# Four-layer hybrid sequence trunk with product-key expert retrieval

A Trainium2 kernel in Tile, and a series of changes to it. Each change is traced through the code, then its result is given.

The kernel runs 256 tokens, in two blocks of 128, through four layers whose mixers are `hgrn`, `fox`, `ssd` and `hgrn`; each is followed by a product-key search that gathers expert rows into seven `GB` slots. Python generators interleave the side work of one stage (projections, mixer, queries) with the expert work of the stage before it, and the order in which they trace instructions is the order from which dependencies and semaphores are derived. Weights come as numbered units: `loads` issues their DMAs into a ring of three, into kept space, or into borrowed `homes` in the arena, and `half` uses them up in order. The first pass, while `lone[0]` is true, transposes the raw residual times the norm weights into `xT` and applies each token's inverse root from `rts` only after the projections. Matmul results pass through PSUM pools `ps`, `pj` and `acc`, and evacuations put in `deferred` are traced by `flush` at the end of each slot.

## The inputs

The reference program's inputs, by name, type and shape:

~~~text
x: float32 [1, 256, 1024]
norm_mix: float32 [4, 1024]
norm_ffn: float32 [4, 1024]
norm_final: float32 [1024]
hgrn_lb_logits: float32 [4, 1024]
hgrn_w_in: float32 [2, 1024, 4096]
hgrn_gnorm: float32 [2, 128]
hgrn_w_out: float32 [2, 1024, 1024]
fox_w_in: float32 [1, 1024, 3088]
fox_b_f: float32 [1, 16]
fox_w_out: float32 [1, 1024, 1024]
ssm_w_in: float32 [1, 1024, 6176]
ssm_conv_w: float32 [1, 4, 4096]
ssm_conv_b: float32 [1, 4096]
ssm_dt_bias: float32 [1, 32]
ssm_a_log: float32 [1, 32]
ssm_d: float32 [1, 32]
ssm_gnorm: float32 [1, 2048]
ssm_w_out: float32 [1, 2048, 1024]
peer_w_q: float32 [4, 1024, 2048]
peer_keys: float32 [4, 8, 2, 128, 128]
peer_u: float32 [4, 16384, 1024]
peer_v: float32 [4, 16384, 1024]
~~~

## The kernel

This version passes the check below. Parts that the changes do not touch are left out, as marked.

~~~python
from contextlib import ExitStack
from itertools import chain
import numpy as np
import concourse.bass as bass
import concourse.tile as tile
from concourse import mybir
from concourse._compat import with_exitstack
F32 = mybir.dt.float32
I32 = mybir.dt.int32
U32 = mybir.dt.uint32
U8 = mybir.dt.uint8
AF = mybir.ActivationFunctionType
OP = mybir.AluOpType
AX = mybir.AxisListType
P = 128
T = 256
D = 1024
DC = D // P
DEPTH = 4
EPS = 1e-6
UNIT = 2048
HALF = UNIT // 2
TOPK = 16
NQ = TOPK // 2
NGB = 7
NRAW = 3
MIX = 10464
STAGES = 2 * DEPTH
KEEP = (1, 4, 7, 10)
FREE = {"hg": 0, "fox": 64 + 8 * T + 2 * D, "ssd": 352 + 4 * D + 96}
SPACE = 7 * D + P
KIND = ("hg", "fox", "ssd", "hg")
SIDE = (43.3, 34.6, 37.5, 100, 100, 38.6, 38.4, 1.8)
SPAN = 56
CONST = {}
def _constants():
    p = np.arange(P)[:, None]
    f = np.arange(P)[None, :]
    chunk_f = f // 32
    tri = (p <= f)
    tri256 = (p <= np.arange(256)[None, :])
    mid = chunk_f * 32 + 15
    rb = []
    rb.append(tri.astype(np.float32))
    rb.append(tri.astype(np.float32) - (p <= mid))
    cols = np.concatenate([np.arange(0, 32), np.arange(64, 96)])[None, :]
    rb.append(((p > cols) & (p < (cols // 32 + 1) * 32)).astype(np.float32))
    cols = np.arange(0, 64)[None, :]
    rb.append(((p > cols) & (p < 64)).astype(np.float32))
    cols = np.concatenate([np.arange(32, 64), np.arange(96, 128)])[None, :]
    rb.append(((p <= cols) & (p >= (cols // 32) * 32)).astype(np.float32))
    cols = np.arange(64, 128)[None, :]
    rb.append(((p <= cols) & (p >= 64)).astype(np.float32))
    parts = [
        ("tri256", tri256),
        ("neg256", np.concatenate([np.zeros((P, P)), np.where(tri.T, 0.0, -1e30)], axis=1)),
        ("after", (p > f)),
        ("rb", np.concatenate(rb, axis=1)),
        ("iota", np.broadcast_to(np.arange(TOPK)[None, :], (P, TOPK))),
        ("mean128", np.full((P, P), 1.0 / 128)),
    ]
    off, arrs = 0, []
    for name, a in parts:
        a = np.ascontiguousarray(a.astype(np.float32))
        CONST[name] = (off, a.shape[1])
        off += a.shape[1]
        arrs.append(a)
    return np.ascontiguousarray(np.concatenate(arrs, axis=1))
# ... lines 69 to 78 left out
def _cols(v):
    return np.ascontiguousarray(v.reshape(-1, P).T)
def _rows(v):
    r = np.zeros((P, 32), np.float32)
    r[:, :v.shape[0]] = v[None]
    return r
PARAMS = {}
UNITS = {}
# ... lines 87 to 92 left out
    def cols(w, *cuts):
        return np.concatenate([w[:, c * 512:(c + 1) * 512] for c in cuts], axis=1)
# ... lines 95 to 102 left out
    def small(m):
        m = np.concatenate([m, np.zeros((m.shape[0], 32 - m.shape[1]), m.dtype)], axis=1)
        return np.ascontiguousarray(m.reshape(DC, P, 32).transpose(1, 0, 2)).reshape(P, DC * 32)
# ... lines 106 to 127 left out
def trunk(ctx: ExitStack, tc: tile.TileContext, d: dict, out: bass.AP):
    nc = tc.nc
    SB = bass.MemoryType.PSUM
    cpool = ctx.enter_context(tc.tile_pool(name="c", bufs=1))
    rawp = ctx.enter_context(tc.tile_pool(name="raw", bufs=NRAW))
    wk2 = ctx.enter_context(tc.tile_pool(name="wk2", bufs=2))
    psp = ctx.enter_context(tc.tile_pool(name="ps", bufs=4, space=SB))
    pjp = ctx.enter_context(tc.tile_pool(name="pj", bufs=2, space=SB))
    accp = ctx.enter_context(tc.tile_pool(name="acc", bufs=2, space=SB))
# ... lines 137 to 139 left out
    cst = cpool.tile([P, ncst], F32, name="cst")
    par = cpool.tile([P, npar], F32, name="par")
    fst = cpool.tile([P, P + 8 * 2 * DEPTH], F32, name="fst")
    sizes = (("h", 2 * D), ("xT", D), ("XR", 2 * D), ("keys", UNIT), ("SS", 2048), ("mix", MIX), ("kept", len(KEEP) * UNIT),
             ("gb", NGB * 2 * D))
    arena = cpool.tile([P, sum(n for _, n in sizes)], F32, name="arena")
# ... lines 146 to 151 left out
    XR = at_["XR"].rearrange("p (g n) -> p g n", g=2)
    keys = at_["keys"].rearrange("p (g k) -> p g k", g=16)
    SS = at_["SS"].rearrange("p (h c k) -> p h c k", h=8, c=2)
    GB = [at_["gb"][:, i * 2 * D:(i + 1) * 2 * D] for i in range(NGB)]
# ... lines 156 to 158 left out
        def __getattr__(self, name):
            def f(o, *a, **k):
                dve[0] += 0.17 + 0.00102 * max([o.free_size()] + [i.free_size() for i in a if hasattr(i, "free_size")])
                return getattr(nc.vector, name)(o, *a, **k)
            return f
# ... lines 164 to 168 left out
    def act(o, i, f, **k):
        if f not in ghosts:
            table[0] = f
        nc.scalar.activation(o, i, f, **k)
    def C(name):
        o, n = CONST[name]
        return cst[:, o:o + n]
    def PR(name):
        o, n = PARAMS[name]
        return par[:, o:o + n]
# ... lines 179 to 181 left out
    eps = cpool.tile([P, 1], F32, name="eps")
    spare = cpool.tile([P, 1], F32, name="spare")
    rts = [cpool.tile([P, 6], F32, name="rts%d" % i) for i in range(2)]
    trimask = cpool.tile([P, 4, P], U8, name="trimask")
    m64 = cpool.tile([P, 64], F32, name="m64")
    pe = [0.0]
    def mm(o, w, m, start, stop):
        pe[0] += max(0.27, 0.0017 * m.free_size())
        nc.tensor.matmul(o, w, m, start=start, stop=stop)
    def turn(o, i):
        pe[0] += 0.27
        nc.tensor.transpose(o, i, ident)
    top = [0]
    lone = [True]
    def al(n):
        o = top[0]
        top[0] += n
        assert top[0] <= MIX, top[0]
        return mix[:, o:o + n]
    def bank():
        return psp.tile([P, 512], F32, name="ps")
# ... lines 203 to 218 left out
    def loads():
        while order:
            u = order[-1]
            if u == "rest":
                nc.sync.dma_start(cst, d["const"])
                nc.sync.dma_start(par, d["par"])
            elif u in ("factors", "heads", "states"):
                if u not in over:
                    return
            elif u == "x":
                nc.sync.dma_start(h[:, 1], d["x"][1])
            elif u == "keys":
                nc.sync.dma_start(keys, d["keys"][0].rearrange("p (g k) -> p g k", g=16))
            else:
                nm, i = stream[u]
                keep = nm[0] != "w" and i in KEEP
                if keep:
                    k = KEEP.index(i) * UNIT
                    r = at_["kept"][:, k:k + UNIT]
                elif u in homes:
                    r = homes[u]
                elif pos[0] < NRAW:
                    pos[0] += 1
                    r = rawp.tile([P, UNIT], F32, name="raw")
                else:
                    return
                if u == 0:
                    for e in (slice(0, HALF), slice(HALF, UNIT)):
                        nc.sync.dma_start(r[:, e], d[nm][i][:, e])
                elif not keep or (nm, i) not in kept:
                    nc.sync.dma_start(r, d[nm][i])
                if keep:
                    kept.add((nm, i))
                raws[u] = r, keep or u in homes
            order.pop()
    def free(what):
        over.add(what)
        loads()
    def half(nm, use):
        u, k = divmod(pos[1], 2)
        assert stream[u][0] == nm, (stream[u], nm)
        use(raws[u][0].rearrange("p (k c n) -> p k c n", k=2, c=2)[:, k])
        pos[1] += 1
        if k:
            pos[0] -= not raws.pop(u)[1]
            loads()
    def project(nm, ub, names):
        for key in names:
            b = pjp.tile([P, 512], F32, name="pj")
            for k in range(4):
                def use(w):
                    for c in range(2):
                        mm(b, xT[:, 2 * k + c], w[:, c], 2 * k + c == 0, 2 * k + c == DC - 1)
                half(nm, use)
                if k == 3:
                    ub[key] = b
                yield
    def out_project(nm, yT, acc):
        n = len(yT)
        for g in range(n // 4):
            for e in range(2):
                if g == 0:
                    acc.append(pjp.tile([P, 512], F32, name="pj"))
                for k in range(2):
                    def use(w):
                        for c in range(2):
                            i = 4 * g + 2 * k + c
                            mm(acc[e], yT[i], w[:, c], i == 0, i == n - 1)
                    half(nm, use)
                    yield
    late = []
    deferred = []
    later = deferred.append
    def flush():
        fs = deferred[:]
        deferred.clear()
        for f in fs:
            f()
    def slot(*fs):
        for f in fs:
            f()
        yield
        flush()
        yield
    class Plan:
        def __init__(self):
            self.slots = {}
        def pe(self, n, f, *a):
            self.slots.setdefault(n, ([], []))[0].append(lambda: f(*a))
        def at(self, n, f, *a):
            self.slots.setdefault(n, ([], []))[1].append(lambda: f(*a))
        def halves(self, ns, gen):
            for n in ns:
                for _ in range(2):
                    self.pe(n, lambda: next(gen))
        def run(self, most):
            for n in range(max(self.slots) + 1):
# ... lines 316 to 324 left out
                yield from slot(lambda: deferred.extend(fs))
    def turned(src, use, n=4):
        b = bank().rearrange("p (c t) -> p c t", c=4)
        for c in range(n):
            turn(b[:, c], src[:, c * P:(c + 1) * P])
        later(lambda: use(b))
    def weighed(row, q, b):
        c = slice(4 * q, 4 * q + 4)
        tm(xT[:, c], b, weights[:, 8 * row + 4 * q:8 * row + 4 * q + 4].unsqueeze(2).to_broadcast([P, 4, P]), op=OP.mult)
    def half_turned(row, e):
        turned(h[:, 0, e * 512:(e + 1) * 512], lambda b: weighed(row, e, b))
    def half_squared(rt, e, xn):
        act(xn[:, e * 512:(e + 1) * 512], h[:, 0, e * 512:(e + 1) * 512], AF.Square, accum_out=rt[:, e:e + 1])
    def roots(rt):
        r = rt[:, 2:3]
        tm(r, rt[:, 0:1], rt[:, 1:2], op=OP.add)
        act(r, r, AF.Sqrt, scale=1.0 / D, bias=eps)
        vec.reciprocal(r, r)
    def normed(t, acc, row, xn, alone=False):
        st = wk2.tile([P, 4], F32, name="st")
        es = [slice(e * 512, (e + 1) * 512) for e in range(2)]
        r = st[:, 2:3]
        def add(e):
            tm(h[:, t, es[e]], acc[e], h[:, t, es[e]], op=OP.add)
        def square(e):
            act(xn[:, es[e]], h[:, t, es[e]], AF.Square, accum_out=st[:, e:e + 1])
        def root():
            tm(r, st[:, 0:1], st[:, 1:2], op=OP.add)
            act(r, r, AF.Sqrt, scale=1.0 / D, bias=eps)
        def scale():
            vec.reciprocal(r, r)
            for e in range(2):
                if last and t and e:
                    act(xn[:, es[e]], row[:, es[e]], AF.Copy, scale=r)
                elif last and t:
                    vec.tensor_scalar(xn[:, es[e]], row[:, es[e]], r, None, op0=OP.mult)
                elif last:
                    stt(xn[:, es[e]], h[:, t, es[e]], r, row[:, es[e]], op0=OP.mult, op1=OP.mult)
                if last:
                    nc.sync.dma_start(out[t * P:(t + 1) * P, es[e]], xn[:, es[e]])
                else:
                    vec.tensor_scalar(xn[:, es[e]], h[:, t, es[e]], r, None, op0=OP.mult)
        last = not isinstance(row, int)
        both = [lambda e=e: square(e) for e in range(2)]
        if acc is not None:
            adds = [lambda e=e: add(e) for e in range(2)]
            if alone:
                yield from slot(lambda: deferred.extend(adds))
            else:
                both = [adds[0], both[0], adds[1], both[1]]
                if last and t:
                    for e in range(2):
                        both.insert(2 + 3 * e, lambda e=e: tm(row[:, es[e]], h[:, t, es[e]], row[:, es[e]], op=OP.mult))
                if last and t:
                    both.insert(2, lambda: act(spare, eps, AF.Sqrt))
        yield from slot(lambda: deferred.extend(both))
        for f in (root, scale):
            yield from slot(lambda: later(f))
        if not last:
            yield from slot(*(lambda q=q: turned(xn[:, es[q]], lambda b: weighed(row, q, b)) for q in range(2)))
    def hgrn(l, t, carry):
        j = l // 3
        top[0] = 0
        K, LF, SG, V, KD = (al(D) for _ in range(5))
        QT = SG.rearrange("p (h t) -> p h t", h=8)
        S = al(D).rearrange("p (h v) -> p h v", h=8)
        AT = al(D).rearrange("p (h t) -> p h t", h=8)
        QE = KD.rearrange("p (h v) -> p h v", h=8)
        gn = al(P)
        mark = top[0]
        LB, OMLB = al(D), al(D)
# ... lines 396 to 398 left out
        EI = al(512).rearrange("p (h n) -> p h n", h=4)
        KM, QM, KX, QX = EI, E4[:, :, P:2 * P], E4[:, :, 2 * P:3 * P], E4[:, :, 3 * P:4 * P]
        TM = al(512)
        Y = [LF[:, q * 512:(q + 1) * 512] for q in range(2)]
        yT = K.rearrange("p (c t) -> p c t", c=8)
        ms = wk2.tile([P, 2, 4], F32, name="ms")
# ... lines 405 to 407 left out
        def bounds():
# ... lines 409 to 414 left out
            w = wk2.tile([P, 8, 8], F32, name="lbw", bufs=1)
# ... lines 416 to 422 left out
            for q in range(2):
# ... lines 424 to 427 left out
                act(OMLB[:, sl[q]], b, AF.Identity, scale=-1.0, bias=1.0)
        r, rq, rh = (rts[0][:, i:i + 1] for i in (2, 3, 4)) if lone[0] else (1.0, float(P) ** -0.5, 0.5)
        def forget(g):
            act(K[:, sl[g]], ub.pop("f%d" % g), AF.Sigmoid, scale=r)
        def bounded(g):
            if j:
                tm(K[:, sl[g]], K[:, sl[g]], OMLB[:, sl[g]], op=OP.mult)
                tm(K[:, sl[g]], K[:, sl[g]], LB[:, sl[g]], op=OP.add)
        def logs():
            act(LF, K, AF.Ln)
        def inputs():
            vec.tensor_scalar(K, K, -1.0, 1.0, op0=OP.mult, op1=OP.add)
        def decay_to_end(g):
            b = bank()
            mm(b, after, LF[:, sl[g]], True, True)
            later(lambda: act(KD[:, sl[g]], b, AF.Exp))
        def decayed(g):
            tm(KD[:, sl[g]], KD[:, sl[g]], K[:, sl[g]], op=OP.mult)
        def queries(g):
            act(TM, ub.pop("q%d" % g), AF.Copy, scale=rq)
        def queries_turn(g):
            turned(TM, lambda b: nc.scalar.copy(QT[:, 4 * g:4 * g + 4], b))
        def values(g):
            act(V[:, sl[g]], ub.pop("v%d" % g), AF.Copy, scale=r)
        def exponents(q, k):
            o = 0 if t else P
            b = bank()
            mm(b[:, o:], LF[:, (4 * q + k) * P:(4 * q + k + 1) * P], rb[:, o:], True, True)
            later(lambda: act(E4[:, k, o:], b[:, o:], AF.Exp))
            later(lambda: act(EI[:, k], b[:, P:2 * P], AF.Exp, scale=-1.0))
        def keys_turn(q):
            def factors(bk):
# ... lines 460 to 463 left out
                tm(KX[:, :, 64:128], bk[:, :, 0:64], KX[:, :, 64:128], op=OP.mult)
            turned(K[:, sl[q]], factors)
        def queries_factors(q):
            qt = QT[:, q * 4:q * 4 + 4]
# ... lines 468 to 474 left out
        def intra(q):
# ... lines 476 to 482 left out
            later(lambda: vec.copy_predicated(AT[:, q * 4:q * 4 + 4], trimask, ba))
        def state(q):
            b = bank()
            for k in range(4):
                hs = slice((q * 4 + k) * P, (q * 4 + k + 1) * P)
                mm(b[:, k * P:(k + 1) * P], KD[:, hs], V[:, hs], True, True)
            later(lambda: nc.scalar.copy(S[:, q * 4:q * 4 + 4], b.rearrange("p (h v) -> p h v", h=4)))
        def heads_out(q):
            b = ob[q] = bank()
            for k in range(4):
                hh = q * 4 + k
                hs = slice(hh * P, (hh + 1) * P)
                o = b[:, k * P:(k + 1) * P]
                mm(o, AT[:, hh], V[:, hs], True, t == 0)
                if t:
                    mm(o, QE[:, hh], S[:, hh], False, True)
            later(lambda: act(TM, b, AF.Square))
        def heads_mean(q):
            vec.tensor_reduce(ms[:, q], TM.rearrange("p (h n) -> p h n", h=4), axis=AX.X, op=OP.add)
            act(ms[:, q], ms[:, q], AF.Sqrt, scale=1.0 / P, bias=eps)
        def heads_scale(q):
            vec.reciprocal(ms[:, q], ms[:, q])
            tm(Y[q].rearrange("p (h n) -> p h n", h=4), ob.pop(q).rearrange("p (h n) -> p h n", h=4),
               ms[:, q].unsqueeze(2).to_broadcast([P, 4, P]), op=OP.mult)
        def gates(g):
            sg, b = SG[:, sl[g]], ub.pop("g%d" % g)
            act(sg, b, AF.Tanh, scale=rh)
            gate_in[g] = b
        def gated(g):
            sg = SG[:, sl[g]]
            stt(sg, sg, 1.0, gate_in.pop(g), op0=OP.add, op1=OP.mult)
            stt(Y[g], Y[g], rh, SG[:, sl[g]], op0=OP.mult, op1=OP.mult)
            y4 = Y[g].rearrange("p (h n) -> p h n", h=4)
            tm(y4, y4, gn[:, None, :].to_broadcast([P, 4, P]), op=OP.mult)
        def heads_turn(q):
            turned(Y[q], lambda b: nc.scalar.copy(yT[:, 4 * q:4 * q + 4], b))
        p = Plan()
        nm = "hg%d" % j
        p.halves(range(16), project(nm, ub, ["f0", "f1", "q0", "q1", "v0", "v1", "g0", "g1"]))
        p.at(0, bounds)
        for g in range(2):
# ... lines 524 to 537 left out
        for q in range(2):
            for k in range(4):
                p.pe(5 + 4 * q + k // 2, exponents, q, k)
            p.pe(7 + 4 * q, keys_turn, q)
            p.at(8 + 4 * q, queries_factors, q)
            if lone[0]:
                late.append(lambda q=q: state(q))
            elif t == 0:
                p.pe(10 + 2 * q, state, q)
            p.pe(11 + 3 * q, heads_out, q)
            if not (lone[0] and q):
                p.at(12 + 3 * q, heads_mean, q)
                p.at(13 + 3 * q, heads_scale, q)
                p.at(13 + 2 * q, gates, q)
                p.at(14 + 2 * q, gated, q)
            else:
                p.at(14, heads_mean, q)
                p.at(14, heads_scale, q)
                p.at(14, lambda: act(spare, eps, AF.Tanh))
                p.at(14, free, "factors")
                p.at(15, gates, q)
                p.at(15, gated, q)
                p.at(17, free, "heads")
            p.pe(15 + 2 * q, heads_turn, q)
        carry["acc"] = acc
        gen = out_project(nm, [yT[:, i] for i in range(8)], acc)
        p.halves(range(16, 19), gen)
# ... lines 565 to 594 left out
        def steps():
            yield from log1p_exp(z, w)
            use(z, w[2])
            yield
        return first, steps()
    def fox(l, t, carry):
        top[0] = 0
        LF = al(64).rearrange("p (t n) -> p t n", t=2)
        KT = al(8 * T).rearrange("p (b t) -> p b t", b=8)
        V = al(2 * D).rearrange("p (t n) -> p t n", t=2)
        QT = al(8 * P).rearrange("p (b t) -> p b t", b=8)
        TM = [al(512) for _ in range(2)]
        SC = [al(512).rearrange("p (i s) -> p i s", i=2) for _ in range(4)]
        PT = [al(512).rearrange("p (i s t) -> p i s t", i=2, s=2) for _ in range(2)]
        YT = al(8 * P).rearrange("p (c t) -> p c t", c=8)
# ... lines 610 to 612 left out
        def forget(z, w):
            lf = LF[:, t]
            vec.tensor_scalar(lf, z, 0.0, -1.0, op0=OP.min, op1=OP.mult)
            stt(lf, w, 2.0, lf, op0=OP.mult, op1=OP.add)
        gate = small_proj("wf", "bf", forget, al(128))
        def values(g):
            nc.scalar.copy(V[:, t, g * 512:(g + 1) * 512], ub.pop("v%d" % g))
        def queries(g):
            act(TM[0], ub.pop("q%d" % g), AF.Copy, scale=0.125)
        def queries_turn(g):
            turned(TM[0], lambda b: nc.scalar.copy(QT[:, 4 * g:4 * g + 4], b))
        def keys_(g):
            nc.scalar.copy(TM[1], ub.pop("k%d" % g))
        def keys_turn(g):
            turned(TM[1], lambda b: nc.scalar.copy(KT[:, 4 * g:4 * g + 4, own], b))
# ... lines 628 to 640 left out
        def shares(j, bs):
            sc = SC[j % 4][:, :, 0:nk * P]
            st = sts[j] = wk2.tile([P, 4], F32, name="fst", bufs=4)
# ... lines 644 to 687 left out
    def ssd(l, t, carry):
        top[0] = 0
        DT, DA = (al(64).rearrange("p (t n) -> p t n", t=2) for _ in range(2))
        cwb, ea, suf = al(160), al(32), al(32)
        BT = al(8 * P).rearrange("p (b t) -> p b t", b=8)
        S = al(2 * D)
        HALO = al(96).rearrange("p (b w) -> p b w", w=3)
        CT = al(8 * P).rearrange("p (b t) -> p b t", b=8)
        XT = al(16 * P).rearrange("p (b t) -> p b t", b=16)
        XB = al(512)
        UT = al(512)
        UF = [al(4 * 131) for _ in range(2)]
        U = [u.rearrange("p (b t) -> p b t", b=4) for u in UF]
        TH = al(512).rearrange("p (b t) -> p b t", b=4)
        SQ = TH
        CB = al(T).rearrange("p (g s) -> p g s", g=2)
        LM = [al(T).rearrange("p (i s) -> p i s", i=2) for _ in range(2)]
        SM = al(T).rearrange("p (i s) -> p i s", i=2)
        BK = al(T).rearrange("p (g s) -> p g s", g=2)
        RR = UT[:, 0:T]
        Z = [m[:, 0:4].rearrange("p b t -> p (b t)") for m in (BT, CT)] + [u[:, 0:512] for u in UF]
# ... lines 709 to 718 left out
        def steps(z, w):
            vec.tensor_scalar(DT[:, t], z, 0.0, None, op0=OP.max)
            stt(DT[:, t], w, 2.0, DT[:, t], op0=OP.mult, op1=OP.add)
            stt(DA[:, t], DT[:, t], -1.0, ea, op0=OP.mult, op1=OP.mult)
        gate = small_proj("wdt", "dtb", steps, XB)
        def suffix():
            b = bank()
            mm(b[:, 0:32], tri if t else after, DA[:, t], True, True)
            later(lambda: act(suf, b[:, 0:32], AF.Exp))
        def block(k):
            c, n = divmod(k, 4)
            return (BT[:, 4 * c:4 * c + 4] if n == 0 else CT[:, 4 * c:4 * c + 4] if n == 1
                    else XT[:, 8 * c + 4 * n - 8:8 * c + 4 * n - 4])
        def col(k):
            c, n = divmod(k, 4)
            return (16, 24)[n] + 4 * c if n < 2 else 8 * c + 4 * n - 8
        def evac(k):
            nc.scalar.copy(UT, ub.pop(k))
        def evac_turn(k):
            u, c = U[k % 2], slice(col(k), col(k) + 4)
            later(lambda: vec.tensor_copy(u[:, :, 0:3], HALO[:, c]))
            turned(UT, lambda b: nc.scalar.copy(u[:, :, 3:131], b))
# ... lines 741 to 755 left out
        def silu(k):
            stt(block(k), TH, 1.0, block(k), op0=OP.add, op1=OP.mult)
        def products(j):
            b = bank().rearrange("p (g s) -> p g s", g=4)
            for i in range(2):
                mm(b[:, i], BT[:, 2 * j + i], CT[:, 2 * j + i], True, True)
            later(lambda: tm(CB, b[:, 0:2], tri[:, None, :].to_broadcast([P, 2, P]), op=OP.mult))
        def steps_of(x, j, w):
            return (x.rearrange("p (h c) -> p h c", h=8), w[:, 8 * j:8 * j + 8].unsqueeze(2).to_broadcast([P, 8, 64]))
# ... lines 765 to 768 left out
            def inputs():
                x, w = steps_of(b, j, DT[:, t])
                tm(XB.rearrange("p (h c) -> p h c", h=8), x, w, op=OP.mult)
# ... lines 772 to 777 left out
            def use():
                y, w = steps_of(b, j, suf)
                tm(S[:, j * 512:(j + 1) * 512].rearrange("p (h c) -> p h c", h=8), y, w, op=OP.mult)
# ... lines 781 to 786 left out
        def to_end(j):
            x, w = steps_of(XB, j, suf)
            tm(S[:, j * 512:(j + 1) * 512].rearrange("p (h c) -> p h c", h=8), x, w, op=OP.mult)
        def state(j):
            b = bank()
            for i in range(2):
                g = 2 * j + i
                mm(b[:, i * T:(i + 1) * T], BK[:, i], S[:, g * T:(g + 1) * T], True, True)
            later(lambda: nc.scalar.copy(S[:, j * 512:(j + 1) * 512], b))
        def masks(q):
            for i in range(2):
                act(SM[:, i], after, AF.Copy, scale=DA[:, t, 2 * q + i:2 * q + i + 1])
        def decay(q):
# ... lines 800 to 802 left out
            later(lambda: act(LM[q % 2], b[:, 0:2], AF.Exp))
        def weighed(q):
            lm = LM[q % 2]
            tm(lm, lm, CB[:, q // 2 % 2, None, :].to_broadcast([P, 2, P]), op=OP.mult)
# ... lines 807 to 814 left out
        def gates(g):
            b = gate_in[g] = ub.pop("z%d" % g)
            act(Z[g], b, AF.Tanh, scale=0.5)
        def gates_times(g):
            stt(Z[g], Z[g], 1.0, gate_in.pop(g), op0=OP.add, op1=OP.mult)
        def gates_turn(g):
            y = XT[:, 4 * g:4 * g + 4]
            turned(Z[g], lambda b: stt(y, y, 0.5, b, op0=OP.mult, op1=OP.mult))
            later(lambda: act(SQ, y, AF.Square))
# ... lines 824 to 828 left out
        def group_root(g):
            act(RR, sums.pop(g), AF.Sqrt, scale=0.5, bias=eps)
# ... lines 831 to 870 left out
        for j in range(4):
            n = ins[4 * j + 35] + 1
            p.at(n, gates, j)
            p.at(n + 1, gates_times, j)
        for j, n in enumerate([24, 26, 29, 31]):
            p.pe(n, gates_turn, j)
            p.pe(n + 1, group_norm, j)
            p.at(n + 1, group_root, j)
            p.at(n + 2, group_scale, j)
        gen2 = out_project("ssm", [XT[:, i] for i in range(16)], acc)
        for n in [31, 32, 33, 34] * 3 + [35, 36] * 2:
            p.pe(n, lambda: next(gen2))
        yield from p.run(99)
        carry["acc"] = acc
    scored, got, routed = set(), {}, [0]
    def queries(s, carry):
        l = s // 2
        ub = {}
        top[0] = FREE[KIND[l]]
        QB = al(512)
        QT = al(512).rearrange("p (g t) -> p g t", g=4)
        root = 1.0 if s else rts[1][:, 2:3]
        def evac(g):
            act(QB, ub.pop(g), AF.Copy, scale=root)
        def turns(g):
            turned(QB, lambda b: nc.scalar.copy(QT, b))
        def score(g):
            assert s == 0 or routed[0] > 8 * (s - 1) + 2 * g + 1, (s, g, routed)
            b = bank()
            for i in range(4):
                mm(b[:, i * P:(i + 1) * P], QT[:, i], keys[:, 4 * g + i], True, True)
            def use():
                nc.scalar.copy(SS[:, 2 * g:2 * g + 2], b.rearrange("p (h c k) -> p h c k", h=2, c=2))
                scored.update((s, 2 * g + i) for i in range(2))
            later(use)
        def alone():
            b = pjp.tile([P, 512], F32, name="pj")
            ws = [raws[pos[1] // 2 + i][0].rearrange("p (k n) -> p k n", k=4) for i in range(2)]
            for hh in range(2):
                e, c = slice(hh * 256, hh * 256 + 256), slice(2 * hh, 2 * hh + 2)
                def products(ks):
                    for k in ks:
                        mm(b[:, e], xT[:, k], ws[k // 4][:, k % 4, e], k == 0, k == DC - 1)
                if hh == 0:
                    carry["sum"](1)
                    products(range(2))
                    carry["turn"](1)
                    flush()
                    products(range(2, 4))
                    roots(rts[1])
                    for g in range(2):
                        for j in range(2):
                            vec.tensor_copy(rts[1][j * 64:j * 64 + 64, 3 + g:4 + g], rts[1][g * 64:g * 64 + 64, 2:3])
                    products(range(4, DC))
                else:
                    products(range(DC))
                yield from slot(lambda: later(lambda: act(QB[:, e], b[:, e], AF.Copy, scale=root)))
                yield from slot(lambda: turned(QB[:, e], lambda b: nc.scalar.copy(QT[:, c], b[:, 0:2]), n=2))
                sb = bank()
                for i in range(2):
                    mm(sb[:, i * P:(i + 1) * P], QT[:, 2 * hh + i], keys[:, 2 * hh + i], True, True)
                yield from slot(lambda: later(lambda: nc.scalar.copy(SS[:, hh], sb[:, 0:256].rearrange("p (c k) -> p c k", c=2))))
                scored.add((s, hh))
            for _ in range(4):
                half("wq%d" % l, lambda w: None)
        if not s:
            yield from alone()
        p = Plan()
        gs = range(0 if s else 1, 4)
        p.halves(range(2 * len(gs)), project("wq%d" % l, ub, gs))
        for i, g in enumerate(gs):
            p.at(2 * i + 1, evac, g)
            p.pe(2 * i + 2, turns, g)
            p.pe(2 * i + 3, score, g)
        for n, _ in enumerate(p.run(99)):
            yield
            while n % 2 and s and routed[0] < min(8 * s, 8 * s - 6 + len([1 for k in scored if k[0] == s])):
                yield "wait"
    def top16(chains):
# ... lines 950 to 961 left out
    def route(s, hh):
        l = s // 2
        sv = wk2.tile([P, 2, TOPK], F32, name="sv")
        si = wk2.tile([P, 2, TOPK], U32, name="si")
        sf = wk2.tile([P, 2, TOPK], F32, name="sf")
        cs = wk2.tile([P, TOPK, TOPK], F32, name="cs", bufs=1)
        ts = wk2.tile([P, TOPK], F32, name="ts")
        ti = wk2.tile([P, TOPK], U32, name="ti")
        ab = wk2.tile([P, 2, TOPK], U32, name="ab")
        af = wk2.tile([P, 2, TOPK], F32, name="af")
        eq = wk2.tile([P, 2, TOPK, TOPK], F32, name="eq", bufs=1)
        ix = wk2.tile([P, 2, NQ], I32, name="ix", bufs=4)
        gs = wk2.tile([P, 2, 2, NQ], F32, name="gs", bufs=4)
        gt = wk2.tile([P, 4], F32, name="gt")
        ig = wk2.tile([P, 2, TOPK], F32, name="ig")
# ... lines 977 to 998 left out
        yield
        igv = ig.rearrange("p c (q j) -> p c q j", j=2)
        places = [(slice(j * 64, j * 64 + 64), g, slice(g * 64, g * 64 + 64), j) for j in range(2) for g in range(2)]
        def scaled():
            vec.reciprocal(r, z)
            vec.tensor_scalar(ig[:, 1], ig[:, 1], r, None, op0=OP.mult)
        scaled()
        yield
        for o, g, i, j in places:
            vec.tensor_copy(gs[o, g], igv[i, :, :, j])
        vec.tensor_copy(ix, gs[:, :, 0])
        got[s, hh] = ix, gs
    def route_first():
        sv = wk2.tile([P, 2, TOPK], F32, name="sv")
        si = wk2.tile([P, 2, TOPK], U32, name="si")
        sf = wk2.tile([P, 2, TOPK], F32, name="sf")
        cs = wk2.tile([P, TOPK, TOPK], F32, name="cs", bufs=1)
        ts = wk2.tile([P, TOPK], F32, name="ts")
        ti = wk2.tile([P, TOPK], U32, name="ti")
        ab = wk2.tile([P, 2, TOPK], U32, name="ab").rearrange("p c k -> p (c k)")[:, 0:TOPK]
        af = wk2.tile([P, 2, TOPK], F32, name="af").rearrange("p c k -> p (c k)")[:, 0:TOPK]
        eq = wk2.tile([P, 2, TOPK, TOPK], F32, name="eq", bufs=1).rearrange("p c k j -> p (c k j)")
        ix = wk2.tile([P, 2, NQ], I32, name="ix", bufs=4)
        gs = wk2.tile([P, 2, 2, NQ], F32, name="gs", bufs=4)
        gt = wk2.tile([P, 4], F32, name="gt")
        ig = wk2.tile([P, 2, TOPK], F32, name="ig")
        igv = ig.rearrange("p c (q j) -> p c q j", j=2)
        places = [(slice(j * 64, j * 64 + 64), g, slice(g * 64, g * 64 + 64), j) for g in range(2) for j in range(2)]
        c8 = eq[:, 0:64]
        def halves_top(r):
            for c in range(2):
                vec.max(sv[:, c, r], SS[:, 0, c])
            for c in range(2):
                vec.max_index(si[:, c, r], sv[:, c, r], SS[:, 0, c])
            vec.tensor_copy(sf[:, :, r], si[:, :, r])
        def sums(o, n):
            tm(o, sv[:, 0, 0:n].unsqueeze(2).to_broadcast([P, n, n]), sv[:, 1, 0:n][:, None, :].to_broadcast([P, n, n]),
               op=OP.add)
        def numbers(r, src, bits):
            n = 1 << bits
            vec.max(ts[:, r], src)
            vec.max_index(ti[:, r], ts[:, r], src)
            vec.tensor_scalar(ab[:, 0:8], ti[:, r], bits, None, op0=OP.logical_shift_right)
            vec.tensor_scalar(ab[:, 8:16], ti[:, r], n - 1, None, op0=OP.bitwise_and)
            vec.tensor_copy(af, ab)
            e = eq[:, 64:64 + 16 * n].rearrange("p (k j) -> p k j", k=16)
            tm(e, C("iota")[:, None, 0:n].to_broadcast([P, 16, n]), af.unsqueeze(2).to_broadcast([P, 16, n]), op=OP.is_equal)
            e4 = e.rearrange("p (c k) j -> p c k j", c=2)
            tm(e4, e4, sf[:, :, 0:n].unsqueeze(2).to_broadcast([P, 2, 8, n]), op=OP.mult)
            vec.tensor_reduce(af, e, axis=AX.X, op=OP.add)
            stt(ig[:, 0, r], af[:, 0:8], float(P), af[:, 8:16], op0=OP.mult, op1=OP.add)
            q = slice(r.start // 2, r.stop // 2)
            for o, g, i, j in places:
                vec.tensor_copy(ix[o, g, q], igv[i, 0, q, j])
        lo, hi = slice(0, 8), slice(8, 16)
        halves_top(lo)
        sums(c8.rearrange("p (a b) -> p a b", a=8), 8)
        numbers(lo, c8, 3)
        got[0, 0] = ix, gs
        while GB[sent[0]] is not homes[22]:
            fetch(sent[0])
            sent[0] += 1
        vec.match_replace(c8, ts[:, lo], c8, -3.0e38)
        for c in range(2):
            vec.match_replace(SS[:, 0, c], sv[:, c, lo], SS[:, 0, c], -3.0e38)
        halves_top(hi)
        sums(cs, TOPK)
        vec.tensor_copy(cs[:, lo, lo], c8.rearrange("p (a b) -> p a b", a=8))
        numbers(hi, cs.rearrange("p a b -> p (a b)"), 4)
        m, z, r = (gt[:, i:i + 1] for i in range(3))
        vec.tensor_scalar(m, ts[:, 0:1], -1.0, None, op0=OP.mult)
        act(ig[:, 1], ts, AF.Exp, bias=m, accum_out=z)
        vec.reciprocal(r, z)
        vec.tensor_scalar(ig[:, 1], ig[:, 1], r, None, op0=OP.mult)
        for o, g, i, j in places:
            vec.tensor_copy(gs[o, g, 1], igv[i, 1, :, j])
        routed[0] = 1
    heads = [(s, hh) for s in range(STAGES) for hh in range(8)]
    cur = [None]
    def route_steps(n, limit):
        while n > 0 and routed[0] < min(limit, len(heads)):
            if cur[0] is None:
                if heads[routed[0]] not in scored:
                    return
                cur[0] = route(*heads[routed[0]])
            if next(cur[0], cur) is cur:
                cur[0] = None
                routed[0] += 1
            n -= 1
    def repeated():
        todo = []
        for g in range(2):
            for e in range(2):
                b = bank()
                for c in range(4):
                    for j in range(2):
                        mm(b[j * 64:j * 64 + 64, c * P:(c + 1) * P], xT[:, 4 * e + c, g * 64:g * 64 + 64], ident, True, True)
                todo.append((XR[:, g, e * 512:(e + 1) * 512], b))
        return todo
# ... lines 1098 to 1100 left out
    sent = [0]
    def fetch(n):
        (s, hh, q), g = pairs[n // 2], n % 2
        nc.gpsimd.indirect_dma_start(GB[n % NGB], None, d["uv"],
                                     bass.IndirectOffsetOnAxis(ap=got[s, hh][0][:, g, q:q + 1], axis=0))
    def fetches(n):
        while sent[0] < 2 * len(pairs) and sent[0] < 2 * n + NGB and pairs[sent[0] // 2][:2] in got:
            fetch(sent[0])
            sent[0] += 1
    def dot(i, g):
        if g == 0:
            acts[i] = wk2.tile([P, 3, 2], F32, name="dots", bufs=4)
        u = GB[(2 * i + g) % NGB][:, 0:D]
        stt(u, u, 1.0, XR[:, g], op0=OP.mult, op1=OP.mult, accum_out=acts[i][:, 0, g:g + 1])
    def warm(n, b, x):
        for _ in range(n):
            nc.tensor.matmul(b, x[:, 0:P], x[:, 0:512], start=True, stop=True)
    def spread(i):
        s, hh, q = pairs[i]
        a = acts.pop(i)
        dg = wk2.tile([P, 2, 64], F32, name="dg", bufs=4)
# ... lines 1122 to 1126 left out
        if hh == 0 and q == 0:
            accs[s] = [accp.tile([P, 512], F32, name="acc") for _ in range(2)]
# ... lines 1129 to 1135 left out
    mixers = {"hg": hgrn, "fox": fox, "ssd": ssd}
    def ready(s, acc):
        l, t = s // 2, s % 2
        carry = {}
        xn = mix[:, FREE[KIND[l]]:FREE[KIND[l]] + D]
        if lone[0]:
            def begin():
                for e in range(2):
                    half_turned(l, e)
                    later(lambda e=e: half_squared(rts[0], e, xn))
            def columns():
                roots(rts[0])
                for i, v in ((3, float(P) ** -0.5), (4, 0.5)):
                    vec.tensor_scalar(rts[0][:, i:i + 1], rts[0][:, 2:3], v, None, op0=OP.mult)
            def summed(e):
                c = slice(e * 512, (e + 1) * 512)
                tm(h[:, 0, c], carry["acc"][e], h[:, 0, c], op=OP.add)
                half_squared(rts[1], e, xn)
                if e == 0:
                    act(spare, eps, AF.Sqrt)
            carry["sum"], carry["turn"] = summed, lambda e: half_turned(DEPTH + l, e)
            yield from slot(begin)
            yield from slot(lambda: later(columns))
        else:
            yield from normed(t, acc, l, xn, alone=True)
        if s and t == 0:
            nc.sync.dma_start(keys, d["keys"][l].rearrange("p (g k) -> p g k", g=16))
        yield from mixers[KIND[l]](l, t, carry)
        if not lone[0]:
            yield from normed(t, carry["acc"], DEPTH + l, xn)
        yield from queries(s, carry)
    def side(s):
        if s + 1 < STAGES:
            yield from ready(s + 1, accs.pop(s - 1) if s else None)
        else:
            nc.sync.dma_start(mix[:, 0:D], d["last"].to_broadcast([P, D]))
            yield from normed(0, accs.pop(s - 1), mix[:, 0:D], mix[:, D:2 * D], alone=True)
    nc.sync.dma_start(h[:, 0], d["x"][0])
    nc.sync.dma_start(fst, d["first"])
    nc.vector.memset(eps, EPS)
    zeros = at_["XR"][:, 0:512]
    nc.vector.memset(zeros, 0.0)
    warm(2, accp.tile([P, 512], F32, name="acc"), zeros)
    act(spare, eps, AF.Sqrt)
    first = ready(0, None)
    for _ in range(2):
        next(first)
    loads()
    for _ in range(2):
        next(first)
    nc.vector.tensor_copy(trimask, tri[:, None, :].to_broadcast([P, 4, P]))
    tm(m64, ident[:, 0:64], ident[:, 64:P], op=OP.add)
    while (0, 0) not in scored:
        next(first)
    lone[0] = False
    route_first()
    for i, (o, b) in enumerate(repeated()):
        act(o, b, AF.Copy, scale=rts[1][:, 3 + i // 2:4 + i // 2])
    next(first)
    while pos[1] < 2 * 24:
        next(first)
        next(first)
    for f in late:
        f()
    flush()
    free("states")
    for s in range(STAGES):
        work = side(s) if s else chain(first, side(0))
        state = {"open": False, "done": False, "pe": 0.0, "dve": 0.0, "cost": 0.0, "slot": 0}
        def products_(force=False):
            state["slot"] += 1
            if state["done"] or not (force or state["cost"] < SIDE[s] * state["slot"] / SPAN):
                return
            state["pe"], state["dve"] = pe[0], dve[0]
            r = next(work, work)
            state["done"] = r is work
            state["open"] = r is None
            state["pe"] = pe[0] - state["pe"]
            state["dve"] = dve[0] - state["dve"]
        def others():
            if state["open"]:
                d0 = dve[0]
                next(work)
                state["open"] = False
                state["cost"] += max(state["pe"] / 4.6, (state["dve"] + dve[0] - d0) / 2.2, 0.5)
        for i in range(64 * s, 64 * s + 64):
# ... lines 1222 to 1252 left out
def kernel(**inputs):
# ... lines 1254 to 1257 left out
    aps = {k: nc.dram_tensor("in_" + k, a.shape, mybir.dt.from_np(a.dtype), kind="ExternalInput").ap()
           for k, a in arrays.items()}
    out = nc.dram_tensor("out_0", (T, D), F32, kind="ExternalOutput").ap()
# ... lines 1261 to 1265 left out
~~~

## The check

Each version is built for the chip and then run in the instruction-level simulator with its race detector on. The run must end, and the outputs must be finite and agree with the reference within bounds. A version can fail by a data race (a PSUM bank conflict among them), a semaphore race, a deadlock, NaN or inf, wrong values, a read of memory that it has not written, or a refusal by the build. The simulator fills memory that was never written with NaN and refuses most reads of bytes that still belong to an earlier tile. Tile gives a tile its slot at its first write; tiles of one tag take their slots in the order in which the code first writes them, while other ready work may be reordered; a deadlock over slots is found when the kernel is built.

## Change 1, to the kernel above

~~~diff
--- before.py
+++ after.py
@@ -30,7 +30,7 @@
 FREE = {"hg": 0, "fox": 64 + 8 * T + 2 * D, "ssd": 352 + 4 * D + 96}
 SPACE = 7 * D + P
 KIND = ("hg", "fox", "ssd", "hg")
-SIDE = (43.3, 34.6, 37.5, 100, 100, 38.6, 38.4, 1.8)
+SIDE = (42.3, 34.6, 37.5, 100, 100, 38.6, 38.4, 1.8)
 SPAN = 56
 CONST = {}
 def _constants():
@@ -286,7 +286,6 @@
                             mm(acc[e], yT[i], w[:, c], i == 0, i == n - 1)
                     half(nm, use)
                     yield
-    late = []
     deferred = []
     later = deferred.append
     def flush():
@@ -541,7 +540,7 @@
             p.pe(7 + 4 * q, keys_turn, q)
             p.at(8 + 4 * q, queries_factors, q)
             if lone[0]:
-                late.append(lambda q=q: state(q))
+                carry.setdefault("late", []).append(lambda q=q: state(q))
             elif t == 0:
                 p.pe(10 + 2 * q, state, q)
             p.pe(11 + 3 * q, heads_out, q)
@@ -929,7 +928,12 @@
                 sb = bank()
                 for i in range(2):
                     mm(sb[:, i * P:(i + 1) * P], QT[:, 2 * hh + i], keys[:, 2 * hh + i], True, True)
-                yield from slot(lambda: later(lambda: nc.scalar.copy(SS[:, hh], sb[:, 0:256].rearrange("p (c k) -> p c k", c=2))))
+                later(lambda: nc.scalar.copy(SS[:, hh], sb[:, 0:256].rearrange("p (c k) -> p c k", c=2)))
+                if hh == 0:
+                    for f in carry["late"]:
+                        f()
+                    free("states")
+                yield from slot()
                 scored.add((s, hh))
             for _ in range(4):
                 half("wq%d" % l, lambda w: None)
@@ -1015,8 +1019,8 @@
         cs = wk2.tile([P, TOPK, TOPK], F32, name="cs", bufs=1)
         ts = wk2.tile([P, TOPK], F32, name="ts")
         ti = wk2.tile([P, TOPK], U32, name="ti")
-        ab = wk2.tile([P, 2, TOPK], U32, name="ab").rearrange("p c k -> p (c k)")[:, 0:TOPK]
-        af = wk2.tile([P, 2, TOPK], F32, name="af").rearrange("p c k -> p (c k)")[:, 0:TOPK]
+        ab = wk2.tile([P, 2, TOPK], U32, name="ab")
+        af = wk2.tile([P, 2, TOPK], F32, name="af")
         eq = wk2.tile([P, 2, TOPK, TOPK], F32, name="eq", bufs=1).rearrange("p c k j -> p (c k j)")
         ix = wk2.tile([P, 2, NQ], I32, name="ix", bufs=4)
         gs = wk2.tile([P, 2, 2, NQ], F32, name="gs", bufs=4)
@@ -1038,15 +1042,17 @@
             n = 1 << bits
             vec.max(ts[:, r], src)
             vec.max_index(ti[:, r], ts[:, r], src)
-            vec.tensor_scalar(ab[:, 0:8], ti[:, r], bits, None, op0=OP.logical_shift_right)
-            vec.tensor_scalar(ab[:, 8:16], ti[:, r], n - 1, None, op0=OP.bitwise_and)
-            vec.tensor_copy(af, ab)
-            e = eq[:, 64:64 + 16 * n].rearrange("p (k j) -> p k j", k=16)
-            tm(e, C("iota")[:, None, 0:n].to_broadcast([P, 16, n]), af.unsqueeze(2).to_broadcast([P, 16, n]), op=OP.is_equal)
-            e4 = e.rearrange("p (c k) j -> p c k j", c=2)
-            tm(e4, e4, sf[:, :, 0:n].unsqueeze(2).to_broadcast([P, 2, 8, n]), op=OP.mult)
-            vec.tensor_reduce(af, e, axis=AX.X, op=OP.add)
-            stt(ig[:, 0, r], af[:, 0:8], float(P), af[:, 8:16], op0=OP.mult, op1=OP.add)
+            vec.tensor_scalar(ab[:, 0, r], ti[:, r], bits, None, op0=OP.logical_shift_right)
+            vec.tensor_scalar(ab[:, 1, r], ti[:, r], n - 1, None, op0=OP.bitwise_and)
+            vec.tensor_copy(af[:, :, r], ab[:, :, r])
+            for c in range(2):
+                e = eq[:, 64 + c * 8 * n:64 + (c + 1) * 8 * n].rearrange("p (k j) -> p k j", k=8)
+                tm(e, C("iota")[:, None, 0:n].to_broadcast([P, 8, n]), af[:, c, r].unsqueeze(2).to_broadcast([P, 8, n]),
+                   op=OP.is_equal)
+                tm(e, e, sf[:, c, None, 0:n].to_broadcast([P, 8, n]), op=OP.mult)
+            vec.tensor_reduce(af[:, :, r], eq[:, 64:64 + 16 * n].rearrange("p (c k j) -> p c k j", c=2, k=8), axis=AX.X,
+                              op=OP.add)
+            stt(ig[:, 0, r], af[:, 0, r], float(P), af[:, 1, r], op0=OP.mult, op1=OP.add)
             q = slice(r.start // 2, r.stop // 2)
             for o, g, i, j in places:
                 vec.tensor_copy(ix[o, g, q], igv[i, 0, q, j])
@@ -1055,9 +1061,7 @@
         sums(c8.rearrange("p (a b) -> p a b", a=8), 8)
         numbers(lo, c8, 3)
         got[0, 0] = ix, gs
-        while GB[sent[0]] is not homes[22]:
-            fetch(sent[0])
-            sent[0] += 1
+        fetches(0)
         vec.match_replace(c8, ts[:, lo], c8, -3.0e38)
         for c in range(2):
             vec.match_replace(SS[:, 0, c], sv[:, c, lo], SS[:, 0, c], -3.0e38)
@@ -1192,13 +1196,9 @@
     for i, (o, b) in enumerate(repeated()):
         act(o, b, AF.Copy, scale=rts[1][:, 3 + i // 2:4 + i // 2])
     next(first)
-    while pos[1] < 2 * 24:
+    while pos[1] < 2 * 25:
         next(first)
         next(first)
-    for f in late:
-        f()
-    flush()
-    free("states")
     for s in range(STAGES):
         work = side(s) if s else chain(first, side(0))
         state = {"open": False, "done": False, "pe": 0.0, "dve": 0.0, "cost": 0.0, "slot": 0}
~~~

The change issues the deferred `state` products inside `alone`, lays `ab` and `af` out per half in `route_first`, replaces its fetch loop with `fetches(0)`, and advances `first` one unit further. Two things are to be checked: whether `state` reads `KD` and `V` before loads released by `free("states")` can overwrite them, and whether each `GB` slot `fetches(0)` fills has had its last read as a weight home.

`state(q)` traces four matmuls on `KD[:, hs]` and `V[:, hs]`, and the two entries of `carry["late"]` cover all eight heads. `free("states")` follows them, so every DMA that its `loads()` call traces comes after those reads, and one that writes their bytes waits for them. The copies into `S`, a separate slice, stay in `deferred` with the copy into `SS`, and `slot()` flushes them. The first place holds.

`fetches(0)` runs while `sent[0] < 2 * 0 + NGB`, so n goes from 0 to 6 and all of `GB[0]` to `GB[6]` are gathered into. The replaced loop stopped at the slot that is `homes[22]`, so unit 22 lives in one of those seven. Eight projections use 32 halves and `out_project` 8, so `pos[1]` is 40 here: `alone` reads units 20 and 21, and unit 22 is first read by `project` from half 44, after `route_first`.

If unit 22 was loaded before that gather, `project` multiplies `xT` by expert rows; if it is loaded after, `dot` reads weights as expert rows. Both are fully ordered and numerically wrong.

Verdict: it gives wrong values.

Result: the version gave wrong values.

~~~text
output 0 (1, 256, 1024): relative error 2.495e-01 (under 2e-2 is asked for); farthest at (0, 44, 47): -4.3851542472839355 for 2.81086802482605
~~~

## Change 2, to the kernel above

~~~diff
--- before.py
+++ after.py
@@ -30,7 +30,7 @@
 FREE = {"hg": 0, "fox": 64 + 8 * T + 2 * D, "ssd": 352 + 4 * D + 96}
 SPACE = 7 * D + P
 KIND = ("hg", "fox", "ssd", "hg")
-SIDE = (43.3, 34.6, 37.5, 100, 100, 38.6, 38.4, 1.8)
+SIDE = (42.3, 34.6, 37.5, 100, 100, 38.6, 38.4, 1.8)
 SPAN = 56
 CONST = {}
 def _constants():
@@ -286,7 +286,6 @@
                             mm(acc[e], yT[i], w[:, c], i == 0, i == n - 1)
                     half(nm, use)
                     yield
-    late = []
     deferred = []
     later = deferred.append
     def flush():
@@ -541,7 +540,7 @@
             p.pe(7 + 4 * q, keys_turn, q)
             p.at(8 + 4 * q, queries_factors, q)
             if lone[0]:
-                late.append(lambda q=q: state(q))
+                carry.setdefault("late", []).append(lambda q=q: state(q))
             elif t == 0:
                 p.pe(10 + 2 * q, state, q)
             p.pe(11 + 3 * q, heads_out, q)
@@ -929,7 +928,12 @@
                 sb = bank()
                 for i in range(2):
                     mm(sb[:, i * P:(i + 1) * P], QT[:, 2 * hh + i], keys[:, 2 * hh + i], True, True)
-                yield from slot(lambda: later(lambda: nc.scalar.copy(SS[:, hh], sb[:, 0:256].rearrange("p (c k) -> p c k", c=2))))
+                later(lambda: nc.scalar.copy(SS[:, hh], sb[:, 0:256].rearrange("p (c k) -> p c k", c=2)))
+                if hh == 0:
+                    for f in carry["late"]:
+                        f()
+                    free("states")
+                yield from slot()
                 scored.add((s, hh))
             for _ in range(4):
                 half("wq%d" % l, lambda w: None)
@@ -1192,13 +1196,9 @@
     for i, (o, b) in enumerate(repeated()):
         act(o, b, AF.Copy, scale=rts[1][:, 3 + i // 2:4 + i // 2])
     next(first)
-    while pos[1] < 2 * 24:
+    while pos[1] < 2 * 25:
         next(first)
         next(first)
-    for f in late:
-        f()
-    flush()
-    free("states")
     for s in range(STAGES):
         work = side(s) if s else chain(first, side(0))
         state = {"open": False, "done": False, "pe": 0.0, "dve": 0.0, "cost": 0.0, "slot": 0}
~~~

The change moves the two deferred `state` calls and `free("states")` into `alone`, after the first head's scores, and advances `first` one weight unit further before the main loop. Two things are to be checked: whether `state` reads `KD` and `V` before any load released by `free("states")` writes over them, and whether `raws` holds every unit that `project` takes up to `2 * 25` halves.

`ready` passes one `carry` to the mixer and to `queries`, and the mixer's generator ends before `alone` starts, so `V` (columns 3072 to 4095 of `mix`) and `KD` (4096 to 5119) are complete. `QB` and `QT` take columns 0 to 1023 and touch neither. Both `state` calls trace their matmuls before `free("states")` calls `loads()`, so any load into those columns is ordered behind the reads. The copies into `S` (5120 to 6143) are flushed by `yield from slot()`. Together with `sb` this holds three of four `ps` banks.

`alone` takes `pos[1]` from 40 to 44, and the loop then traces three slots of two halves, units 22, 23 and 24. "factors", "heads" and "states" are all in `over` before half 44. What `loads` has issued follows from the halves used and the markers freed, and at half 48 both equal those of the kernel above, which takes unit 24 next through `next(work)`. `raws` therefore holds it. The gathers in `route_first` still stop at `homes[22]`, and the loop itself adds none.

Verdict: it passes the check.

Result: the version passed the check.

## Change 3, on top of change 2

~~~diff
--- before.py
+++ after.py
@@ -1179,22 +1179,23 @@
     nc.vector.memset(eps, EPS)
     zeros = at_["XR"][:, 0:512]
     nc.vector.memset(zeros, 0.0)
-    warm(2, accp.tile([P, 512], F32, name="acc"), zeros)
+    warm(3, accp.tile([P, 512], F32, name="acc"), zeros)
     act(spare, eps, AF.Sqrt)
     first = ready(0, None)
     for _ in range(2):
         next(first)
     loads()
-    for _ in range(2):
+    for _ in range(6):
         next(first)
     nc.vector.tensor_copy(trimask, tri[:, None, :].to_broadcast([P, 4, P]))
     tm(m64, ident[:, 0:64], ident[:, 64:P], op=OP.add)
     while (0, 0) not in scored:
         next(first)
     lone[0] = False
-    route_first()
-    for i, (o, b) in enumerate(repeated()):
-        act(o, b, AF.Copy, scale=rts[1][:, 3 + i // 2:4 + i // 2])
+    while (0, 0) not in got:
+        route_steps(1, 1)
+    for o, b in repeated():
+        nc.scalar.copy(o, b)
     next(first)
     while pos[1] < 2 * 25:
         next(first)
~~~

The change adds a warm-up matmul, advances `first` four more steps before the masks are built, routes the first head through `route_steps`, and fills `XR` by plain copies. Two things are to be checked: whether `trimask` and `m64` are written before their first reader, and whether `XR` carries the normalisation that `dot` needs when it is copied from `repeated`'s banks.

`slot` yields twice, so the six calls trace the `columns` slot and slots 0 and 1 of hgrn's plan. The printed reader of `trimask` is the `copy_predicated` in `intra`, which fills `AT`; `exponents` starts at slot 5 and `heads_out` reads `AT` at slot 11. No printed line in slots 0 and 1 reads `m64`. Both masks are traced in time, and the third warm-up matmul only rewrites an `acc` tile with `start=True`.

In this pass `half_turned` transposes raw `h[:, 0]`, and `weighed` multiplies it by `weights` alone. `roots(rts[1])` forms each token's inverse root in column 2, and the four copies lay it out in columns 3 and 4 to match the repeated token rows. `repeated` multiplies `xT` by `ident`, so its banks hold unnormalised rows.

`nc.scalar.copy(o, b)` carries them into `XR` with no factor, and nothing printed now reads columns 3 and 4. `dot` forms its sums with that `XR`, so every stage-0 expert dot product is off by its token's root, and the expert sums are added to `h` as they stand.

Verdict: it gives wrong values.

Result: the version gave wrong values.

~~~text
output 0 (1, 256, 1024): relative error 2.973e-01 (under 2e-2 is asked for); farthest at (0, 41, 759): -1.7846184968948364 for 4.362495422363281
~~~
